# A change to a kernel

A Trainium2 kernel in raw Bass. Each change is traced through the code before it is run; then its result is given, and at the end why.

## The inputs

From the reference program:

~~~python
D_MODEL = 2048
BATCH = 1
SEQ = 256
DEPTH = 2
DEC_BATCH = 8
DEC_SEQ = 4
PAST_LEN = 2048
PAGE_SIZE = 128
N_MIXERS = 2
N_A_LAYERS = (DEPTH + 1) // 2
N_B_LAYERS = DEPTH // 2
A_HEADS = 8
A_DK = D_MODEL // (2 * A_HEADS)
A_DV = D_MODEL // A_HEADS
A_CHUNK = 64
B_EXPAND = 2
B_DINNER = B_EXPAND * D_MODEL
B_HEADDIM = 64
B_HEADS = B_DINNER // B_HEADDIM
B_GROUPS = 8
B_DSTATE = 128
B_DCONV = 4
B_CONV_DIM = B_DINNER + 2 * B_GROUPS * B_DSTATE
B_CHUNK = 128
D_FF = 5632
FFN_CONV = 3
EPS = 1e-6
kernel_name = 'hybrid_mlstm_mamba2_convffn_step'
F32 = jnp.float32
_drawn_inputs = setup_inputs
def setup_inputs(seed: int = 0) -> dict:
    key = jax.random.key(seed)
    ks = iter(jax.random.split(key, 48))
    def nrm(shape, scale):
        return scale * jax.random.normal(next(ks), shape, F32)
    a_cols = 2 * A_HEADS * A_DK + 2 * A_HEADS * A_DV + 2 * A_HEADS
    b_cols = B_DINNER + B_CONV_DIM + B_HEADS
    i_bias = nrm((N_A_LAYERS, A_HEADS), 0.1)
    f_bias = jnp.linspace(3.0, 6.0, A_HEADS, dtype=F32)[None] + nrm((N_A_LAYERS, A_HEADS), 0.1)
    dt0 = jnp.exp(jax.random.uniform(next(ks), (N_B_LAYERS, B_HEADS), F32, math.log(1e-3), math.log(1e-1)))
    b_dt_bias = dt0 + jnp.log(-jnp.expm1(-dt0))
    b_A_log = jnp.log(jax.random.uniform(next(ks), (N_B_LAYERS, B_HEADS), F32, 1.0, 16.0))
    return {
        'x_prompt': nrm((BATCH, SEQ, D_MODEL), 1.0),
        'x_sample': nrm((DEC_BATCH, DEC_SEQ, D_MODEL), 1.0),
        'state_mlstm_C': nrm((N_A_LAYERS, DEC_BATCH, A_HEADS, A_DK, A_DV), 0.3),
        'state_mlstm_n': nrm((N_A_LAYERS, DEC_BATCH, A_HEADS, A_DK), 0.3),
        'state_mlstm_m': nrm((N_A_LAYERS, DEC_BATCH, A_HEADS), 1.0),
        'state_ssm': nrm((N_B_LAYERS, DEC_BATCH, B_HEADS, B_HEADDIM, B_DSTATE), 0.5),
        'state_ssm_conv': nrm((N_B_LAYERS, DEC_BATCH, B_DCONV - 1, B_CONV_DIM), 1.0),
        'state_ffn_conv': nrm((DEPTH, DEC_BATCH, FFN_CONV - 1, 2 * D_FF), 1.0),
        'norm_mix': 1.0 + nrm((DEPTH, D_MODEL), 0.05),
        'norm_ffn': 1.0 + nrm((DEPTH, D_MODEL), 0.05),
        'norm_final': 1.0 + nrm((D_MODEL,), 0.05),
        'a_w_in': nrm((N_A_LAYERS, D_MODEL, a_cols), D_MODEL ** -0.5),
        'a_b_if': jnp.concatenate([i_bias, f_bias], axis=-1),
        'a_w_out': nrm((N_A_LAYERS, A_HEADS * A_DV, D_MODEL), (A_HEADS * A_DV) ** -0.5),
        'b_w_in': nrm((N_B_LAYERS, D_MODEL, b_cols), D_MODEL ** -0.5),
        'b_conv_w': nrm((N_B_LAYERS, B_DCONV, B_CONV_DIM), B_DCONV ** -0.5),
        'b_conv_b': nrm((N_B_LAYERS, B_CONV_DIM), 0.02),
        'b_dt_bias': b_dt_bias,
        'b_A_log': b_A_log,
        'b_D': 1.0 + nrm((N_B_LAYERS, B_HEADS), 0.1),
        'b_norm_w': 1.0 + nrm((N_B_LAYERS, B_DINNER), 0.05),
        'b_w_out': nrm((N_B_LAYERS, B_DINNER, D_MODEL), B_DINNER ** -0.5),
        'f_w_up': nrm((DEPTH, D_MODEL, 2 * D_FF), D_MODEL ** -0.5),
        'f_conv_w': nrm((DEPTH, FFN_CONV, 2 * D_FF), FFN_CONV ** -0.5),
        'f_conv_b': nrm((DEPTH, 2 * D_FF), 0.02),
        'f_w_down': nrm((DEPTH, D_FF, D_MODEL), D_FF ** -0.5),
    }
def setup_inputs(seed=0):
    import zlib
    import numpy as np
    out = dict(_drawn_inputs(seed))
    spreads = {}
    factors = {'f_conv_b': 3.875}
    for name, (base, spread) in spreads.items():
        noise = np.random.default_rng([zlib.crc32(name.encode()), seed]).standard_normal(out[name].shape)
        drawn = base * np.exp(spread * noise) if base else spread * noise
        out[name] = __import__('jax').numpy.asarray(drawn.astype(out[name].dtype))
    for name, factor in factors.items():
        out[name] = (out[name] * factor).astype(out[name].dtype)
    return out
~~~

## The kernel

This version passes the check below. Parts that the changes do not touch are left out, as marked.

~~~python
from contextlib import ExitStack
import numpy as np
import concourse.bass as bass
from concourse import mybir
F32 = mybir.dt.float32
F32R = mybir.dt.float32r
ACT = mybir.ActivationFunctionType
ALU = mybir.AluOpType
P = 128
D_MODEL = 2048
KT = D_MODEL // P
TP, NB, SL = 256, 8, 4
TS = NB * SL
T = TP + TS
# ... lines 15 to 24 left out
SC = TP + P + TS
# ... lines 26 to 37 left out
N_FHALF = 2 * FH + KT
N_BIN = N_F0 + 2 * N_FHALF + 1
# ... lines 40 to 51 left out
class Count:
    def __init__(self, base, *terms):
        self.base, self.terms = base, terms
    def plus(self, n):
        return Count(self.base + n, *self.terms)
    def times(self, n):
        return Count(self.base * n, *[(r, s * n) for r, s in self.terms])
# ... lines 59 to 65 left out
    def value(self):
# ... lines 67 to 70 left out
def wait(eng, sem, count):
    if isinstance(count, int):
        count = Count(count)
    if count.base <= 0:
        return
    eng.wait_ge(sem, count.value)
class Own:
    def __init__(self, eng, sem):
        self.eng, self.sem, self.n = eng, sem, 0
    def mark(self, ins):
        ins.then_inc(self.sem, 1)
        self.n += 1
    def sync(self):
        wait(self.eng, self.sem, self.n)
    def link(self, ins):
        self.mark(ins)
        self.sync()
def trunk(nc, d, o):
    with ExitStack() as ctx:
        def sb(name, shape, dt=F32, stack=ctx):
            return stack.enter_context(nc.sbuf_tensor(name, shape, dt))
        def sem(name):
# ... lines 93 to 99 left out
        ident = sb("ident", [P, P])
        mean_mat = sb("mean_mat", [P, P])
        future = sb("future", [P, SC])
# ... lines 103 to 108 stand in the diff
        b_normw = sb("b_normw", [P, 32, 1])
        b_skip = sb("b_skip", [P, 32, 1])
        b_small = sb("b_small", [64, 2])
        rstd = sb("rstd", [P, T])
        sumsq = sb("sumsq", [P, T])
        work = sb("work", [P, 2, T])
        with ExitStack() as st:
            ones = sb("ones", [P, P], F32, st)
            seg_drop = sb("seg_drop", [8, T], F32, st)
# ... lines 118 to 150 left out
        with ExitStack() as st:
            b_out_hi = sb("b_out_hi", [P, KT, T], F32R, st)
            b_out_lo = sb("b_out_lo", [P, KT, T], F32R, st)
            b_io = sb("b_io", [P, 2, 10, T], F32, st)
            b_sT = sb("b_sT", [P, NB, P], F32, st)
            b_s = sb("b_s", [P, NB, P], F32, st)
            b_sp = sb("b_sp", [P, P], F32, st)
            b_old = sb("b_old", [P, 6, NB * 3], F32, st)
# ... lines 159 to 168 stand in the diff
            b_sel = sb("b_sel", [P, 2, P], F32R, st)
            b_cb = sb("b_cb", [P, SC], F32, st)
            b_dec = sb("b_dec", [P, 2, SC], F32, st)
            b_bt = sb("b_bt", [P, 3, P], F32, st)
            b_x3 = sb("b_x3", [3 * TS, P], F32R, st)
            b_b3 = sb("b_b3", [3 * TS, P], F32R, st)
# ... lines 175 to 183 stand in the diff
        raw_landed = [sem("raw_landed0"), sem("raw_landed1")]
        w_high, w_low, chunk_done, proj_taken, res_added = map(sem, (
            "w_high", "w_low", "chunk_done", "proj_taken", "res_added"))
        consts_in, norm_w_in, y_ready, y_stored = map(sem, (
            "consts_in", "norm_w_in", "y_ready", "y_stored"))
        x_in = [sem(f"x_in{n}") for n in range(4)]
        act_own, dve_own, pool_own, pool_passed, pe_passed = map(sem, (
            "act_own", "dve_own", "pool_own", "pool_passed", "pe_passed"))
        squared, sq_added, mean_ready, var_ready, root_ready = map(sem, (
            "squared", "sq_added", "mean_ready", "var_ready", "root_ready"))
        hn_hi_ready, hn_lo_ready, rstd_ready = map(sem, (
            "hn_hi_ready", "hn_lo_ready", "rstd_ready"))
        a_n_in, ga_exp, ga_onep, ga_ln, ga_logs, ga_rows, ga_turned, ga_done = map(sem, (
            "a_n_in", "ga_exp", "ga_onep", "ga_ln", "ga_logs", "ga_rows", "ga_turned", "ga_done"))
        a_sel_ready, a_scores, a_kv0, a_dlog, a_dexp, a_kv0_tok, a_probs, a_v1, a_v1_tok, a_vmask = map(sem, (
            "a_sel_ready", "a_scores", "a_kv0", "a_dlog", "a_dexp", "a_kv0_tok", "a_probs", "a_v1", "a_v1_tok",
            "a_vmask"))
        a_num, a_htmp, a_hhi, a_hlo, a_cupd, a_cadd, a_cp_ready = map(sem, (
            "a_num", "a_htmp", "a_hhi", "a_hlo", "a_cupd", "a_cadd", "a_cp_ready"))
        a_c_in, a_c_out = [sem("a_c_in0"), sem("a_c_in1")], [sem("a_c_out0"), sem("a_c_out1")]
        a_cp_out, a_nm_out, a_steps, a_otanh, a_klow = map(sem, (
            "a_cp_out", "a_nm_out", "a_steps", "a_otanh", "a_klow"))
        f_old_in, f_prefix, f_tap0, f_tap1, f_conved, f_gated, f_silu, f_prod, f_ahi, f_alo, f_kept, f_new_out = map(sem, (
            "f_old_in", "f_prefix", "f_tap0", "f_tap1", "f_conved", "f_gated", "f_silu", "f_prod", "f_ahi", "f_alo",
            "f_kept", "f_new_out"))
        gb_exp, gb_onep, gb_ln, gb_logs, gb_rows, gb_turned, gb_done, gb_high, gb_low = map(sem, (
            "gb_exp", "gb_onep", "gb_ln", "gb_logs", "gb_rows", "gb_turned", "gb_done", "gb_high", "gb_low"))
        b_old_in, b_prefix, b_tap0, b_taps, b_conved, b_tanh, b_silu, b_kept, b_new_out, b_ztanh, b_zready = map(sem, (
            "b_old_in", "b_prefix", "b_tap0", "b_taps", "b_conved", "b_tanh", "b_silu", "b_kept", "b_new_out",
            "b_ztanh", "b_zready"))
# ... lines 214 to 219 stand in the diff
        b_s_in, b_sT_in, b_s_out, b_sp_out, b_steps, b_xhigh, b_xlow, b_blow = map(sem, (
            "b_s_in", "b_sT_in", "b_s_out", "b_sp_out", "b_steps", "b_xhigh", "b_xlow", "b_blow"))
        def packed(ap):
            return ap[:, TP:T].rearrange("p (b l) -> p b l", l=SL)
        def f_samples(ap):
            return ap[:, TP + 2:FP].rearrange("p (b l) -> p b l", l=SL + 2)
# ... lines 226 to 232 stand in the diff
        block = ctx.enter_context(nc.Block())
        @block.sync
        def _(sp):
            def load(c, src, cols):
                wait(sp, w_low, c.plus(-1))
                sp.dma_start(w_raw[:, c.base % 2, 0:cols], src).then_inc(raw_landed[c.base % 2], 16)
# ... lines 239 to 283 left out
        def _(pe):
            def gemm(c, bank, hi, lo, tiles, first=True, last=True, each=None, at=0, done=True):
                wait(pe, w_low, c.plus(1))
                s, out = c.base % 2, ps[:, bank, 0:T]
                for k, t in enumerate(tiles):
                    if each is not None:
                        each(k)
                    col = slice((at + k) * P, (at + k + 1) * P)
# ... lines 292 to 297 left out
            def mm(out, lhs, rhs, start=True, stop=True):
                return nc.tensor.matmul(out, lhs, rhs, start=start, stop=stop, skip_group_check=True)
# ... lines 300 to 402 left out
            def ffn(layer, c0, n0, ea0, ed0, k):
                norm(k)
                with pe.Fori(0, 2) as h:
                    with pe.Fori(0, FH // 2) as i:
                        for j in range(4):
                            wait(pe, proj_taken, Count(ea0 + j - 3, (h, 2 * FH), (i, 4)))
# ... lines 409 to 426 left out
            def gate_columns_b():
                pe.wait_ge(gb_rows, 1)
                for n, row in enumerate((0, 1, 2)):
# ... lines 430 to 442 stand in the diff
                    turn_blocks(M1, bT)
                    for k in range(4):
                        turn(ps[:, M2, k * P:(k + 1) * P], b_io[:, p, 2 + k, 0:P])
                        m = turn(ps[:, M3, k * P:(k + 1) * P], b_io[:, p, 2 + k, P:TP])
                    m.then_inc(b_cbx, 1)
                if j in (1, 3, 5, 7):
                    k = (j - 1) // 2
                    if j == 1:
                        wait(pe, b_xt_out, u.plus(1))
                        for n in range(4):
                            m = turn(ps[0:TS, M2, n * P:(n + 1) * P], b_io[:, p, 2 + n, TP:T])
                        m.then_inc(b_xs, 1)
                        wait(pe, b_cbx_out, u.plus(1))
                    else:
# ... lines 457 to 481 stand in the diff
                    for half in range(2):
                        mm(ps[:, M0 + half, :], b_x3[:], b_bm[:, 4 * half:4 * half + 4, :])
# ... lines 484 to 494 stand in the diff
                    gemm(c.plus(j), (N_BIN + 10 * p + j) % 4, hn_hi, hn_lo, range(KT))
                    if mixed is not None:
# ... lines 497 to 499 left out
                if mixed is None:
                    pe.wait_ge(gb_done, 1)
                    pe.wait_ge(gb_low, 1)
# ... lines 503 to 522 left out
        def _(act):
            own = Own(act, act_own)
            A = nc.scalar.activation
            def split(c, cols=CH):
                wait(act, raw_landed[c.base % 2], c.half().plus(1).times(16))
                wait(act, chunk_done, c.plus(-1))
                A(w_hi[:, c.base % 2, 0:cols], w_raw[:, c.base % 2, 0:cols], ACT.Copy).then_inc(w_high, 1)
            def norm(k):
                wait(act, var_ready, k + 1)
                A(rstd[:], rstd[:], ACT.Sqrt).then_inc(root_ready, 1)
            def input_high(k, t):
                A(hn_hi[:, t, :], x[:, t, :], ACT.Copy, scale=norm_w[:, k, t:t + 1] if isinstance(t, int)
                  else norm_w[:, k, bass.ds(t, 1)]).then_inc(hn_hi_ready, 1)
            def new_tile(buf, t, added, sq, k):
                wait(act, res_added, added)
                wait(act, sq_added, sq.plus(-1))
                A(work[:, buf, :], x[:, t.value, :], ACT.Square).then_inc(squared, 1)
# ... lines 540 to 599 left out
            def a_mix(u, p, j):
# ... lines 601 to 624 left out
                if j == 3:
                    for e in range(2):
                        wait(act, a_htmp, u.times(2).plus(e + 1))
                        A(a_out_hi[:, u.times(2).plus(e).value, :], a_h[:, e, :], ACT.Copy).then_inc(a_hhi, 1)
                if j == 4:
# ... lines 630 to 632 left out
                    A(a_cp[:], ps[:, M3, 0:A_DV], ACT.Copy).then_inc(a_cp_ready, 1)
# ... lines 634 to 654 left out
            def ffn(layer, c0, ea0, ed0, k):
                first = 2 * FT * layer
                def half(h):
                    last = layer == 1 and h == 1
                    def pair(i, par):
                        m = Count(first // 2 + par).add(h, FH).add(i, 2)
                        for j in range(2):
# ... lines 662 to 665 left out
                            if j == 1:
# ... lines 667 to 670 left out
                                A(packed(th), f_samples(gate)[:, :, 0:SL], ACT.Tanh).then_inc(f_gated, 1)
                            wait(act, proj_taken, n.plus(ea0 + 1))
                            w = lambda tap: f_conv[:, layer, n.value, tap:tap + 1]
                            A(f_u[:, s, 0:FP - 2], f_pad[:, s, 0:FP - 2], ACT.Identity, bias=w(3),
                              scale=w(0)).then_inc(f_tap0, 1)
                        wait(act, f_prod, m.plus(1))
                        A(act_hi[:, Count(par).add(i, 2).value, :], f_act[:, par, :], ACT.Copy).then_inc(f_ahi, 1)
# ... lines 678 to 685 left out
            ffn(0, C_F0, EA_F0, ED_F0, 1)
            split(Count(C_BGATE + 2))
            norm(2)
# ... lines 689 to 706 stand in the diff
                    src = ps[:, M1 if n < 2 else M2, 192 * (n % 2):192 * (n % 2) + 192].rearrange(
# ... lines 708 to 714 stand in the diff
                wait(act, proj_taken, u.times(10).plus(EA_BIN + j + 1))
                n = u.times(6).plus(j)
                if j < 6:
                    wait(act, b_silu, n)
                    w = lambda tap: b_conv[:, n.value, tap:tap + 1]
                    A(b_u[:, 0:BP - 3], b_pad[:, j % 2, 0:BP - 3], ACT.Identity, bias=w(4), scale=w(0)).then_inc(b_tap0, 1)
                else:
# ... lines 722 to 725 left out
                    A(b_th[:, 0:T], b_io[:, p, j, :], ACT.Tanh, scale=0.5).then_inc(b_ztanh, 1)
# ... lines 727 to 732 left out
            def b_mix(u, p, j):
                if j == 1:
                    wait(act, b_cbx, u.plus(1))
                    wait(act, b_wts, u.times(4))
                    wait(act, b_yst, u.times(8))
                    wait(act, b_bmask, u)
                    A(b_cb[:, 0:TP + P], ps[:, M0, 0:TP + P], ACT.Copy)
                    A(b_cb[0:TS, TP + P:SC], ps[0:TS, M0, TP + P:SC], ACT.Copy)
                    A(b_bt[:, 0:2, :], ps[:, M1, 0:2 * P].rearrange("p (b e) -> p b e", b=2), ACT.Copy)
                    for n in (0, 2):
                        A(b_b3[n * TS:(n + 1) * TS, :], ps[0:TS, M1, 2 * P:3 * P], ACT.Copy)
# ... lines 744 to 749 stand in the diff
                    A(b_x3[0:TS, :], b_xw[0:TS, 2, :], ACT.Copy)
                    A(b_x3[TS:2 * TS, :], b_xw[0:TS, 2, :], ACT.Copy).then_inc(b_xhigh, 1)
                if j in (3, 5, 7, 9):
                    k = (j - 3) // 2
                    n = u.times(4).plus(k)
                    wait(act, b_yst, n.times(2).plus(2))
                    wait(act, b_sp_out, n.times(16))
                    A(b_sp[:], ps[:, M3, 0:P], ACT.Copy).then_inc(b_spr, 1)
                    wait(act, b_yg, n.plus(1))
                    A(b_io[:, p, 2 + k, :], b_io[:, p, 6 + k, :], ACT.Square).then_inc(b_gsq, 1)
            def b_group_norm(u, p):
                wait(act, b_gvar, u.plus(1))
                A(b_r[:], b_r[:], ACT.Sqrt).then_inc(b_groot, 1)
                for k in range(4):
                    wait(act, b_gn, u.times(4).plus(k + 1))
                    A(b_out_hi[:, b_place(u, p) + k, :], work[:, k % 2, :], ACT.Copy).then_inc(b_ghi, 1)
# ... lines 766 to 796 left out
        def _(dve):
            own = Own(dve, dve_own)
            V = nc.vector
            STT, TT, TS_ = V.scalar_tensor_tensor, V.tensor_tensor, V.tensor_scalar
            def split(c, cols=CH):
                wait(dve, w_high, c.plus(1))
                s = c.base % 2
                TT(w_lo[:, s, 0:cols], w_raw[:, s, 0:cols], w_hi[:, s, 0:cols].bitcast(F32), ALU.subtract).then_inc(w_low, 1)
            def norm(k):
                wait(dve, mean_ready, k + 1)
                TS_(rstd[:], ps[:, M0, 0:T], EPS, None, ALU.add).then_inc(var_ready, 1)
                wait(dve, root_ready, k + 1)
                V.reciprocal(rstd[:], rstd[:]).then_inc(rstd_ready, 1)
# ... lines 810 to 856 left out
            row = lambda n: a_rows[:, n, :]
# ... lines 858 to 976 left out
            def ffn(layer, c0, n0, ea0, k):
# ... lines 978 to 988 left out
                for s in range(4):
                    V.memset(f_pad[:, s, 0:2], 0.0).then_inc(f_conved, 1)
                norm(k)
                def half(h):
                    last = layer == 1 and h == 1
                    def pair(i, par):
                        m = Count(first // 2 + par).add(h, FH).add(i, 2)
                        for j in range(2):
# ... lines 997 to 1001 left out
                            src = ps[:, (c0 + s) % 4, 0:T]
                            TT(f_pad[:, s, 2:2 + TP], src[:, 0:TP], rstd[:, 0:TP], ALU.mult)
                            TT(f_samples(f_pad[:, s, :])[:, :, 2:], packed(src), packed(rstd), ALU.mult).then_inc(proj_taken, 1)
# ... lines 1005 to 1011 left out
                            wait(dve, proj_taken, n.plus(ea0 + 1))
# ... lines 1013 to 1022 left out
                        TT(packed(prod), packed(prod), f_samples(v)[:, :, 0:SL], ALU.mult).then_inc(f_prod, 1)
                        wait(dve, f_ahi, m.plus(1))
                        t = Count(par).add(i, 2).value
                        TT(act_lo[:, t, :], f_act[:, par, :], act_hi[:, t, :].bitcast(F32), ALU.subtract).then_inc(f_alo, 1)
# ... lines 1027 to 1033 left out
            dve.wait_ge(f_new_out, 16)
            wait(dve, mean_ready, 3)
            for s in range(2):
# ... lines 1037 to 1046 stand in the diff
                    TS_(brow(3), brow(2), 1.0, None, ALU.add).then_inc(gb_onep, 1)
                    dve.wait_ge(gb_onep, 1)
                    own.link(TS_(brow(0), brow(3), -1.0, None, ALU.add))
                    own.link(TT(brow(0), brow(2), brow(0), ALU.subtract))
                    own.link(V.reciprocal(brow(2), brow(3)))
                    own.link(TT(brow(0), brow(0), brow(2), ALU.mult))
                if j == 6:
# ... lines 1054 to 1066 stand in the diff
                wait(dve, chunk_done, c.plus(j + 1))
                src = ps[:, (N_BIN + 10 * p + j) % 4, 0:T]
                if j < 6:
                    wait(dve, b_prefix, u.times(6).plus(j + 1))
                    TT(b_pad[:, j % 2, 3:3 + TP], src[:, 0:TP], rstd[:, 0:TP], ALU.mult)
                    TT(b_samples(b_pad[:, j % 2, :])[:, :, 3:], packed(src), packed(rstd), ALU.mult).then_inc(proj_taken, 1)
                else:
                    TT(b_io[:, p, j, :], src, rstd[:], ALU.mult).then_inc(proj_taken, 1)
            def b_post(u, p, j):
                n = u.times(6).plus(j)
                if j < 6:
                    wait(dve, proj_taken, u.times(10).plus(EA_BIN + j + 1))
# ... lines 1079 to 1081 left out
                    STT(out, pad[:, 1:BP - 2], w(1), out, ALU.mult, ALU.add).then_inc(b_taps, 1)
                    wait(dve, b_taps, n.times(2).plus(1))
                    STT(out, pad[:, 2:BP - 1], w(2), out, ALU.mult, ALU.add).then_inc(b_taps, 1)
                    wait(dve, b_taps, n.times(2).plus(2))
                    STT(out, pad[:, 3:BP], w(3), out, ALU.mult, ALU.add).then_inc(b_conved, 1)
                    wait(dve, b_tanh, n.plus(1))
                    STT(b_io[:, p, j, 0:TP], b_th[:, 0:TP], 1.0, b_u[:, 0:TP], ALU.add, ALU.mult)
                    STT(packed(b_io[:, p, j, :]), b_samples(b_th)[:, :, 0:SL], 1.0, b_samples(b_u)[:, :, 0:SL], ALU.add,
                        ALU.mult).then_inc(b_silu, 1)
# ... lines 1091 to 1097 stand in the diff
            def heads(ap):
                return ap.rearrange("p (h e) -> p h e", e=64)
            def b_mix(u, p, j):
                uv = u.value
                if j == 1:
# ... lines 1103 to 1108 stand in the diff
                    wait(dve, b_cbx_out, u.plus(1))
                    TT(b_b3[TS:2 * TS, :], b_bt[0:TS, 2, :], b_b3[0:TS, :].bitcast(F32), ALU.subtract).then_inc(b_blow, 1)
                if j == 2:
                    wait(dve, b_xs, u.plus(1))
                    TT(heads(b_xdt[0:TS, 2, :]), heads(ps[0:TS, M2, :]),
                       b_dtc[0:TS, uv, 2, :].unsqueeze(2).to_broadcast([TS, 8, 64]), ALU.mult).then_inc(b_xs_out, 1)
                if j in (2, 4, 6, 8):
                    k = (j - 2) // 2
# ... lines 1117 to 1124 stand in the diff
                        STT(b_dec[:, e, TP:TP + P], ps[:, M0 + e, P:TP], col(1, P), future[:, TP:TP + P], ALU.subtract, ALU.max)
                        m = STT(b_dec[0:TS, e, TP + P:SC], ps[0:TS, M0 + e, TP:T], col(2, TS), future[0:TS, TP + P:SC],
                                ALU.subtract, ALU.max)
                    m.then_inc(b_dlog, 1)
            def b_weights(u, j):
                if j in (2, 4, 6, 8):
# ... lines 1131 to 1133 left out
                    TT(b_dec[:], b_dec[:], b_cb[:].unsqueeze(1).to_broadcast([P, 2, SC]), ALU.mult).then_inc(b_wts, 1)
                    wait(dve, b_xhigh, n.plus(1))
                    TT(b_x3[2 * TS:3 * TS, :], b_xw[0:TS, 2, :], b_x3[0:TS, :].bitcast(F32), ALU.subtract).then_inc(b_xlow, 1)
            def b_outputs(u, p, j):
                if j in (3, 5, 7, 9):
# ... lines 1139 to 1148 stand in the diff
                    wait(dve, b_decayed, n.plus(1))
                    for half in range(2):
                        s = b_s[:, 4 * half:4 * half + 4, :]
                        TT(s, s, ps[:, M0 + half, :].rearrange("p (b n) -> p b n", b=4), ALU.add).then_inc(b_sadd, 1)
            def b_group_norm(u, p):
# ... lines 1154 to 1160 stand in the diff
                        wait(dve, b_glo, n.plus(-1))
                    STT(work[:, k % 2, :], b_io[:, p, 6 + k, :], b_normw[:, n.value, 0:1], b_r[:], ALU.mult,
                        ALU.mult).then_inc(b_gn, 1)
                    wait(dve, b_ghi, n.plus(1))
                    t = b_place(u, p) + k
                    TT(b_out_lo[:, t, :], work[:, k % 2, :], b_out_hi[:, t, :].bitcast(F32),
                       ALU.subtract).then_inc(b_glo, 1)
            def b_group(u, p, c, mixed):
                for j in range(10):
# ... lines 1170 to 1179 left out
                        b_outputs(mixed, 1 - p, j + 1)
                    b_post(u, p, j)
                    if mixed is None:
# ... lines 1183 to 1188 stand in the diff
            b_group(Count(1), 1, Count(C_BIN + 10), Count(0))
            with dve.Fori(0, 2) as i:
                for n in range(2):
# ... lines 1192 to 1210 left out
            for t in range(KT):
                STT(x[:, t, :], x[:, t, :], norm_w[:, 4, t:t + 1], rstd[:], ALU.mult, ALU.mult).then_inc(y_ready, 1)
        @block.gpsimd
        def _(pool):
            G = nc.gpsimd
            own = Own(pool, pool_own)
            def until(sem, count):
                wait(pool, sem, count)
                if isinstance(count, Count) and count.terms:
                    pool.sem_inc(pool_passed, 1)
            def add_square(r, buf):
                until(squared, r.plus(1))
                until(sq_added, r)
                G.tensor_tensor(sumsq[:], sumsq[:], work[:, buf, :], ALU.add).then_inc(sq_added, 1)
# ... lines 1225 to 1237 left out
            def a_mix(u, p, j):
                if j == 0:
                    until(a_v1, u)
                    G.tensor_copy(a_sel[:], ident[0:8, bass.ds(u.value, 1)].to_broadcast([8, P])).then_inc(a_sel_ready, 1)
                if j == 1 and not (u.base == A_HEADS - 1 and not u.terms):
                    nxt = u.plus(1)
                    until(a_c_out[1 - p], nxt.half().times(16))
                    pool.dma_start(a_c[:, 1 - p, :, :], d["a_c"][nxt.value]).then_inc(a_c_in[1 - p], 16)
# ... lines 1246 to 1256 left out
            def head(u, p):
# ... lines 1258 to 1267 left out
            def ffn(layer, k):
# ... lines 1269 to 1281 left out
                def half(h):
                    with pool.Fori(0, FH // 2) as i:
                        for s in range(4):
# ... lines 1285 to 1290 left out
                            G.tensor_copy(f_new[:, n.value, 2:].rearrange("p (b k) -> p b k", k=2),
                                          pad[:, :, SL:SL + 2]).then_inc(f_kept, 1)
# ... lines 1293 to 1300 left out
            def load_state(n):
                pool.dma_start(b_sT[:], d["b_sT"][n.value]).then_inc(b_sT_in, 16)
# ... lines 1303 to 1309 left out
            def b_post(u, p, j):
# ... lines 1311 to 1318 left out
                G.tensor_copy(b_new[:, j, 3:].rearrange("p (b k) -> p b k", k=3), pad[:, :, SL:SL + 3]).then_inc(b_kept, 1)
                if j == 5:
                    until(b_prefix, n.plus(1))
                    if u.base < B_GROUPS - 1:
                        pool.dma_start(b_old[:], d["b_old"][u.plus(1).value]).then_inc(b_old_in, 16)
                    until(b_kept, n.plus(1))
                    pool.dma_start(o["bconv"][u.value], b_new[:]).then_inc(b_new_out, 16)
            def b_mix(u, p, j):
                uv = u.value
                def select(k):
                    n = u.times(4).plus(k)
                    until(b_rowsr, n)
                    G.tensor_copy(b_sel[:], head_ident[:, bass.ds(u.times(8).plus(2 * k).value, 2)].unsqueeze(2)
                                  .to_broadcast([P, 2, P])).then_inc(b_selr, 1)
                if j == 0:
                    select(0)
                if j == 1:
                    until(b_cbx_out, u.plus(1))
                    until(b_blow, u.plus(1))
                    G.tensor_tensor(b_bm[:], b_b3[:].bitcast(F32).unsqueeze(1).to_broadcast([3 * TS, NB, P]),
                                    in_batch[:].unsqueeze(2).to_broadcast([3 * TS, NB, P]), ALU.mult).then_inc(b_bmask, 1)
                if j in (2, 4, 6, 8):
                    k = (j - 2) // 2
                    n = u.times(4).plus(k)
                    ch = slice(k * P, (k + 1) * P)
# ... lines 1344 to 1351 left out
                    if k < 3:
                        select(k + 1)
# ... lines 1354 to 1361 stand in the diff
                    n = u.times(4).plus(k)
                    until(b_sadd, n.plus(1).times(2))
# ... lines 1364 to 1369 stand in the diff
                if mixed is not None:
                    b_mix(mixed, 1 - p, 0)
# ... lines 1372 to 1399 left out
def kernel(**inputs):
# ... lines 1401 to 1445 left out
    seg_drop = np.zeros((8, T), np.float32)
    seg_drop[:, starts] = -BIG
    ssm = a["state_ssm"][0].reshape(NB, 32, P, P)
    ins = {
        "x": tiles(x).astype(np.float32, copy=False),
        "ident": np.eye(P, dtype=np.float32),
        "mean_mat": np.full((P, P), 1.0 / D_MODEL, np.float32),
# ... lines 1453 to 1458 stand in the diff
        "f_conv": np.moveaxis(tiles(gate_value(f_tapb)), 1, 2),
        "b_conv": tiles(conv_by_group(b_tapb)),
# ... lines 1461 to 1503 left out
    return tuple(np.ascontiguousarray(v) for v in out)
~~~

## The check

Each version is built for the chip and then run in the instruction-level simulator with its race detector on. The run must end, and the outputs must be finite and agree with the reference within bounds. A version can fail by a data race, a semaphore race, a deadlock, NaN or inf, wrong values, a read of memory that it has not written, or a refusal by the build. The simulator fills memory that was never written with NaN and refuses most reads of bytes that still belong to an earlier tile. The race detector takes semaphore waits and drains, with what follows from them, as order. Queue order serves between TensorE's matmuls and transposes, except in the row-tile case below; on another engine it does not order a compute instruction's write after an earlier compute instruction's read, whatever the distance. It also counts as data races, when nothing orders them, two engines on one PSUM bank and 32-partition quadrant, reads included; two matmuls from different row tiles of one tiling mode into one bank and quadrant; and two Pool instructions in which different Q7 cores both read or both write the same 16 partitions, the cores being counted from each operand's start partition. A wait on an engine's compute instruction covers its earlier compute instructions. Most reads of SBUF or PSUM bytes last written under another tensor's name are refused, padding included.

## Change 1, to the kernel above

~~~diff
--- before.py
+++ after.py
@@ -103,6 +103,7 @@
         seg_keep = sb("seg_keep", [64, T])
         in_batch = sb("in_batch", [3 * TS, NB])
         head_ident = sb("head_ident", [P, 64])
+        fold = sb("fold", [P, TS])
         norm_w = sb("norm_w", [P, 5, KT])
         f_conv = sb("f_conv", [P, 2, 2 * FT, 4])
         b_conv = sb("b_conv", [P, 48, 5])
@@ -159,10 +160,11 @@
             b_new = sb("b_new", [P, 6, (1 + NB) * 3], F32, st)
             b_pad = sb("b_pad", [P, 2, BP], F32, st)
             b_u = sb("b_u", [P, BP], F32, st)
-            b_yi = sb("b_yi", [P, TS], F32, st)
-            b_rows = sb("b_rows", [64, 3, T], F32, st)
+            b_rows = sb("b_rows", [P, 3, T], F32, st)
             b_nac2 = sb("b_nac2", [P, T], F32R, st)
-            b_rsum = sb("b_rsum", [64, TS + 1], F32, st)
+            b_amp = sb("b_amp", [64, 1], F32, st)
+            b_fade = sb("b_fade", [P, 32, NB], F32, st)
+            b_eas = sb("b_eas", [P, 64], F32, st)
             b_nac = sb("b_nac", [P, B_GROUPS, 3, 8], F32, st)
             b_dtc = sb("b_dtc", [P, B_GROUPS, 3, 8], F32, st)
             b_end = sb("b_end", [P, B_GROUPS, 3, 8], F32, st)
@@ -175,9 +177,13 @@
             b_bm = sb("b_bm", [3 * TS, NB, P], F32R, st)
             b_xdt = sb("b_xdt", [P, 3, 4 * P], F32, st)
             b_xw = sb("b_xw", [P, 3, P], F32, st)
-            b_ea = sb("b_ea", [P, TS], F32, st)
         a_h, a_em, b_r = work, sumsq, sumsq
         b_tmp = b_xdt[0:64, 0:2, 0:T]
+        b_ea4 = b_xdt[0:64, 0, 0:P].rearrange("p (j t) -> p j t", j=4)
+        b_spread = b_xdt[0:64, 1, 0:64 * NB]
+        b_cm = b_rows[:, 1, :].rearrange("p (b x) -> p b x", x=TS + SL)
+        b_cm_of = [b_rows[:, 1, TS * b:TS * (b + 1)] for b in range(NB)]
+        b_ys = b_rows[:, 2, 0:P]
         b_th = work[:, :, :].rearrange("p a t -> p (a t)")[:, 0:BP]
         ps = ctx.enter_context(nc.psum_tensor("ps", [P, 8, 512], F32))
         M0, M1, M2, M3 = 4, 5, 6, 7
@@ -214,6 +220,8 @@
         b_cbx, b_cbx_out, b_xt_out, b_xs, b_xs_out, b_bmask, b_selr, b_rowsr, b_dlog, b_dexp, b_wts, b_xwr = map(sem, (
             "b_cbx", "b_cbx_out", "b_xt_out", "b_xs", "b_xs_out", "b_bmask", "b_selr", "b_rowsr", "b_dlog", "b_dexp",
             "b_wts", "b_xwr"))
+        gb_faded, gb_spread, b_cmr, b_yraw, b_ysr, b_gsum = map(sem, (
+            "gb_faded", "gb_spread", "b_cmr", "b_yraw", "b_ysr", "b_gsum"))
         b_yst, b_decayed, b_sadd, b_spr, b_yg, b_gsq, b_gms, b_gvar, b_groot, b_gn, b_ghi, b_glo = map(sem, (
             "b_yst", "b_decayed", "b_sadd", "b_spr", "b_yg", "b_gsq", "b_gms", "b_gvar", "b_groot", "b_gn", "b_ghi",
             "b_glo"))
@@ -226,7 +234,8 @@
         def b_samples(ap):
             return ap[:, TP + 3:BP].rearrange("p (b l) -> p b l", l=SL + 3)
         CONSTS = [(ident, "ident"), (mean_mat, "mean_mat"), (ones, "ones"), (future, "future"), (seg_keep, "seg_keep"),
-                  (seg_drop, "seg_drop"), (in_batch, "in_batch"), (head_ident, "head_ident"), (f_conv, "f_conv"),
+                  (seg_drop, "seg_drop"), (in_batch, "in_batch"), (head_ident, "head_ident"), (fold, "fold"),
+                  (f_conv, "f_conv"),
                   (b_conv, "b_conv"), (b_normw, "b_normw"), (b_skip, "b_skip"), (b_small, "b_small"),
                   (a_small, "a_small")]
         N_CONSTS = 16 * len(CONSTS)
@@ -430,13 +439,17 @@
                     for b in range(3):
                         w = P if b < 2 else TS
                         m = nc.tensor.transpose(ps[0:w, M1 if n < 2 else M2, 192 * (n % 2) + 64 * b:192 * (n % 2) + 64 * b + 64],
-                                                b_rows[:, row, b * P:b * P + w], ident[0:64, 0:64])
-                m.then_inc(gb_turned, 1)
+                                                b_rows[0:64, row, b * P:b * P + w], ident[0:64, 0:64])
+                pe.wait_ge(gb_faded, 1)
+                nc.tensor.transpose(ps[:, M2, 192:256], b_xdt[0:64, 0, 0:P], ident[0:64, 0:64])
+                pe.wait_ge(gb_spread, 1)
+                mm(ps[:, M3, :], mean_mat[0:64, :], b_spread).then_inc(gb_turned, 1)
             def b_mix(u, p, j):
                 bT, cT = b_io[:, p, 0, :], b_io[:, p, 1, :]
                 if j == 0:
                     wait(pe, b_silu, u.plus(1).times(6))
                     wait(pe, b_gvar, u)
+                    wait(pe, b_ysr, u.times(4))
                     wait(pe, b_sadd, u.times(8))
                     wait(pe, b_spr, u.times(4))
                     score_blocks(M0, bT, cT)
@@ -457,25 +470,28 @@
                         wait(pe, b_sadd, u.times(8).plus(2 * k))
                     wait(pe, b_selr, u.times(4).plus(k + 1))
                     mm(ps[:, M0, 0:T], b_sel[:, 0, :], b_nac2[:])
-                    mm(ps[:, M1, 0:T], b_sel[:, 1, :], b_nac2[:])
-                    one_head = b_sel[0:64, :, :].bitcast(F32)
-                    mm(ps[0:64, M1, T:T + TS], one_head[:, 0, 0:64], b_rsum[:, 0:TS])
-                    mm(ps[64:P, M1, T:T + TS], one_head[:, 1, 0:64], b_rsum[:, 0:TS]).then_inc(b_rowsr, 1)
+                    mm(ps[:, M1, 0:T], b_sel[:, 1, :], b_nac2[:]).then_inc(b_rowsr, 1)
+                    wait(pe, b_cmr, u.plus(1))
+                    wait(pe, b_ysr, u.times(4).plus(k))
+                    wait(pe, b_sT_in, u.times(4).plus(k + 1).times(16))
+                    for b in range(NB):
+                        g = b % 4
+                        m = mm(ps[TS * g:TS * (g + 1), M3, P:2 * P], b_cm_of[b], b_sT[:, b, :], b < 4, b >= 4)
+                    m.then_inc(b_yraw, 1)
                 if j in (2, 4, 6, 8):
                     k = (j - 2) // 2
-                    ch = slice(k * P, (k + 1) * P)
                     wait(pe, b_wts, u.times(4).plus(k + 1))
                     wait(pe, b_xs_out, u.plus(1))
                     wait(pe, b_yg, u.times(4).plus(k))
-                    wait(pe, b_sT_in, u.times(4).plus(k + 1).times(16))
-                    for b in range(NB):
-                        mm(ps[:, M2, T + SL * b:T + SL * (b + 1)], b_sT[:, b, :], cT[:, TP + SL * b:TP + SL * (b + 1)])
-                    for e in range(2):
-                        rows, hc = slice(64 * e, 64 * (e + 1)), slice(k * P + 64 * e, k * P + 64 * (e + 1))
+                    wait(pe, b_ysr, u.times(4).plus(k + 1))
+                    halves = [(slice(64 * e, 64 * (e + 1)), slice(k * P + 64 * e, k * P + 64 * (e + 1))) for e in range(2)]
+                    for e, (rows, hc) in enumerate(halves):
                         mm(ps[rows, M2, 0:TP], b_xdt[:, 0, hc], b_dec[:, e, 0:TP], True, False)
+                    for e, (rows, hc) in enumerate(halves):
                         mm(ps[rows, M2, P:TP], b_xdt[:, 1, hc], b_dec[:, e, TP:TP + P], False, False)
-                        m = mm(ps[rows, M2, TP:T], b_xdt[0:TS, 2, hc], b_dec[0:TS, e, TP + P:SC], False, True)
-                    m.then_inc(b_yst, 1)
+                    for e, (rows, hc) in enumerate(halves):
+                        mm(ps[rows, M2, TP:T], b_xdt[:, 2, hc], b_dec[:, e, TP + P:SC], False, False)
+                    mm(ps[:, M2, TP:T], b_ys, fold[:], False, True).then_inc(b_yst, 1)
                     wait(pe, b_xlow, u.times(4).plus(k + 1))
                     wait(pe, b_bmask, u.plus(1))
                     wait(pe, b_spr, u.times(4).plus(k))
@@ -484,11 +500,11 @@
                     mm(ps[:, M3, 0:P], b_xw[:, 0, :], b_bt[:, 0, :], True, False)
                     mm(ps[:, M3, 0:P], b_xw[:, 1, :], b_bt[:, 1, :], False, True).then_inc(b_yst, 1)
                 if j == 9:
+                    wait(pe, b_gsum, u.plus(1).times(2))
+                    wait(pe, b_yg, u.plus(1).times(4))
+                    mm(ps[:, M2, 0:T], mean_mat[:], b_io[:, p, 2, :], True, False)
                     wait(pe, b_gsq, u.plus(1).times(4))
-                    wait(pe, b_yg, u.plus(1).times(4))
-                    for k in range(4):
-                        m = mm(ps[:, M2, 0:T], mean_mat[:], b_io[:, p, 2 + k, :], k == 0, k == 3)
-                    m.then_inc(b_gms, 1)
+                    mm(ps[:, M2, 0:T], mean_mat[:], b_io[:, p, 5, :], False, True).then_inc(b_gms, 1)
             def b_group(u, p, c, mixed):
                 for j in range(10):
                     wait(pe, proj_taken, u.times(10).plus(EA_BIN + j - 3))
@@ -689,18 +705,19 @@
             def gates_b(j):
                 if j == 5:
                     wait(act, proj_taken, EA_BGATE + 1)
-                    own.link(A(b_rows[:, 1, :], b_rows[:, 1, :], ACT.Identity, bias=b_small[:, 0:1]))
-                    A(b_rsum[:, TS:TS + 1], b_small[:, 1:2], ACT.Exp)
-                    own.link(A(b_tmp[:, 0, :], b_rows[:, 1, :], ACT.Abs))
-                    A(b_rows[:, 2, :], b_tmp[:, 0, :], ACT.Exp, scale=-1.0).then_inc(gb_exp, 1)
+                    own.link(A(b_rows[0:64, 1, :], b_rows[0:64, 1, :], ACT.Identity, bias=b_small[:, 0:1]))
+                    A(b_amp[:], b_small[:, 1:2], ACT.Exp)
+                    own.link(A(b_tmp[:, 0, :], b_rows[0:64, 1, :], ACT.Abs))
+                    A(b_rows[0:64, 2, :], b_tmp[:, 0, :], ACT.Exp, scale=-1.0).then_inc(gb_exp, 1)
                 if j == 6:
                     act.wait_ge(gb_onep, 1)
                     A(b_tmp[:, 1, :], b_tmp[:, 0, :], ACT.Ln).then_inc(gb_ln, 1)
                 if j == 8:
                     act.wait_ge(gb_logs, 1)
-                    A(b_nac2[0:64, :], b_rows[:, 0, :], ACT.Copy).then_inc(gb_high, 1)
-                    A(b_rows[:, 2, :], b_rows[:, 2, :], ACT.Exp, scale=-1.0)
-                    A(b_rsum[:, 0:TS], b_rows[:, 0, TP:T], ACT.Exp, scale=-1.0).then_inc(gb_rows, 1)
+                    A(b_nac2[0:64, :], b_rows[0:64, 0, :], ACT.Copy).then_inc(gb_high, 1)
+                    A(b_rows[0:64, 2, :], b_rows[0:64, 2, :], ACT.Exp, scale=-1.0).then_inc(gb_rows, 1)
+                    A(b_ea4, b_rows[0:64, 0, TP:T].unsqueeze(1).to_broadcast([64, 4, TS]), ACT.Exp,
+                      scale=-1.0).then_inc(gb_faded, 1)
             def gate_columns_b():
                 act.wait_ge(gb_turned, 1)
                 for n, col in enumerate((b_nac, b_dtc, b_end)):
@@ -708,7 +725,12 @@
                         "p (b g h) -> p g b h", b=3, g=B_GROUPS)
                     for b in range(3):
                         w = P if b < 2 else TS
-                        m = A(col[0:w, :, b, :], src[0:w, :, b, :], ACT.Copy)
+                        A(col[0:w, :, b, :], src[0:w, :, b, :], ACT.Copy)
+                A(b_eas[:], ps[:, M2, 192:256], ACT.Copy)
+                for e in range(2):
+                    rows = slice(64 * e, 64 * (e + 1))
+                    m = A(b_fade[rows, :, :], ps[rows, M3, :].rearrange("p (m e b) -> p e m b", e=2, b=NB)[:, e, :, :],
+                          ACT.Copy, scale=float(D_MODEL))
                 m.then_inc(gb_done, 1)
                 act.wait_ge(gb_done, 1)
             def b_first_tap(u, p, j):
@@ -744,6 +766,14 @@
                     A(b_bt[0:TS, 2, :], ps[0:TS, M1, 2 * P:3 * P], ACT.Copy).then_inc(b_cbx_out, 1)
                 if j in (2, 4, 6, 8):
                     k = (j - 2) // 2
+                    n = u.times(4).plus(k)
+                    wait(act, b_yraw, n.plus(1))
+                    wait(act, b_yst, n.times(2))
+                    for e in range(2):
+                        head = n.times(2).plus(e).value
+                        col = slice(head, head + 1) if isinstance(head, int) else bass.ds(head, 1)
+                        m = A(b_ys[:, 64 * e:64 * (e + 1)], ps[:, M3, P + 64 * e:P + 64 * (e + 1)], ACT.Copy, scale=b_eas[:, col])
+                    m.then_inc(b_ysr, 1)
                     wait(act, b_dlog, u.times(4).plus(k + 1))
                     A(b_dec[:], b_dec[:], ACT.Exp, scale=-1.0).then_inc(b_dexp, 1)
                     wait(act, b_xwr, u.times(4).plus(k + 1))
@@ -1037,10 +1067,11 @@
                 V.memset(b_pad[:, s, 0:3], 0.0).then_inc(b_conved, 1)
             V.memset(b_cb[:], 0.0)
             V.memset(b_dec[:], 0.0)
+            V.memset(b_xdt[:, 2, :], 0.0)
             split(Count(C_BGATE + 2))
             norm(2)
-            TT(b_rows[:, 1, :], ps[0:64, (N_BIN - 1) % 4, 0:T], rstd[0:64, :], ALU.mult).then_inc(proj_taken, 1)
-            brow = lambda n: b_rows[:, n, :] if n < 3 else b_tmp[:, n - 3, :]
+            TT(b_rows[0:64, 1, :], ps[0:64, (N_BIN - 1) % 4, 0:T], rstd[0:64, :], ALU.mult).then_inc(proj_taken, 1)
+            brow = lambda n: b_rows[0:64, n, :] if n < 3 else b_tmp[:, n - 3, :]
             def gates_b(j):
                 if j == 5:
                     dve.wait_ge(gb_exp, 1)
@@ -1054,13 +1085,16 @@
                     dve.wait_ge(gb_ln, 1)
                     own.link(TT(brow(4), brow(4), brow(0), ALU.add))
                     own.link(STT(brow(1), brow(1), 0.0, brow(4), ALU.max, ALU.add))
-                    own.link(TS_(brow(4), brow(1), b_rsum[:, TS:TS + 1], None, ALU.mult))
+                    own.link(TS_(brow(4), brow(1), b_amp[:], None, ALU.mult))
                     own.link(V.tensor_tensor_scan(brow(0), seg_keep[:], brow(4), 0.0, ALU.mult, ALU.add))
                 if j == 9:
                     dve.wait_ge(gb_high, 1)
-                    TT(b_nac2[64:P, :], b_rows[:, 0, :], b_nac2[0:64, :].bitcast(F32), ALU.subtract).then_inc(gb_low, 1)
+                    TT(b_nac2[64:P, :], b_rows[0:64, 0, :], b_nac2[0:64, :].bitcast(F32), ALU.subtract).then_inc(gb_low, 1)
+                    dve.wait_ge(gb_faded, 1)
+                    TT(b_spread.rearrange("p (h b) -> p h b", b=NB), head_ident[0:64, :].unsqueeze(2).to_broadcast([64, 64, NB]),
+                       b_ea4[:, 0, SL - 1:TS:SL].unsqueeze(1).to_broadcast([64, 64, NB]), ALU.mult).then_inc(gb_spread, 1)
                 if j == 7:
-                    own.link(TS_(b_rows[:, 2, 0:TP], b_rows[:, 0, 0:TP], -1.0, b_rows[:, 0, TP - 1:TP], ALU.mult, ALU.add))
+                    own.link(TS_(b_rows[0:64, 2, 0:TP], b_rows[0:64, 0, 0:TP], -1.0, b_rows[0:64, 0, TP - 1:TP], ALU.mult, ALU.add))
                     end = packed(brow(0))[:, :, SL - 1:SL].to_broadcast([64, NB, SL])
                     TT(packed(brow(2)), end, packed(brow(0)), ALU.subtract).then_inc(gb_logs, 1)
             def b_take(u, p, c, j):
@@ -1091,7 +1125,7 @@
                 else:
                     wait(dve, b_ztanh, u.times(4).plus(j - 6 + 1))
                     STT(b_io[:, p, j, :], b_th[:, 0:T], 1.0, b_io[:, p, j, :], ALU.add, ALU.mult).then_inc(b_zready, 1)
-            B_STEPS = 4 * 3 + 1
+            B_STEPS = 4 + 1
             def b_link(u, k, ins):
                 ins.then_inc(b_steps, 1)
                 wait(dve, b_steps, u.times(B_STEPS).plus(k))
@@ -1103,6 +1137,7 @@
                     wait(dve, b_cbx, u.plus(1))
                     wait(dve, b_xwr, u.times(4))
                     wait(dve, b_yst, u.times(8))
+                    V.tensor_copy(b_cm[:, :, 0:SL], packed(b_io[:, p, 1, :])).then_inc(b_cmr, 1)
                     TT(heads(b_xdt[:, 0, :]), heads(ps[:, M2, :]), b_dtc[:, uv, 0, :].unsqueeze(2).to_broadcast([P, 8, 64]), ALU.mult)
                     TT(heads(b_xdt[:, 1, :]), heads(ps[:, M3, :]), b_dtc[:, uv, 1, :].unsqueeze(2).to_broadcast([P, 8, 64]),
                        ALU.mult).then_inc(b_xt_out, 1)
@@ -1117,8 +1152,6 @@
                     n = u.times(4).plus(k)
                     wait(dve, b_rowsr, n.plus(1))
                     wait(dve, b_yst, n.times(2))
-                    wait(dve, b_decayed, n)
-                    V.tensor_copy(b_ea[:], ps[:, M1, T:T + TS])
                     for e in range(2):
                         col = lambda b, w: b_nac[0:w, uv, b, 2 * k + e:2 * k + e + 1]
                         STT(b_dec[:, e, 0:TP], ps[:, M0 + e, 0:TP], col(0, P), future[:, 0:TP], ALU.subtract, ALU.max)
@@ -1139,10 +1172,8 @@
                     k = (j - 3) // 2
                     n = u.times(4).plus(k)
                     wait(dve, b_yst, n.times(2).plus(1))
-                    b_link(u, 3 * k + 1, TT(b_yi[:], ps[:, M2, T:T + TS], b_ea[:], ALU.mult))
                     y = b_io[:, p, 2 + k, :]
-                    b_link(u, 3 * k + 2, STT(y, b_io[:, p, 2 + k, :], b_skip[:, n.value, 0:1], ps[:, M2, 0:T], ALU.mult, ALU.add))
-                    b_link(u, 3 * k + 3, TT(y[:, TP:T], y[:, TP:T], b_yi[:], ALU.add))
+                    b_link(u, k + 1, STT(y, b_io[:, p, 2 + k, :], b_skip[:, n.value, 0:1], ps[:, M2, 0:T], ALU.mult, ALU.add))
                     wait(dve, b_zready, n.plus(1))
                     TT(b_io[:, p, 6 + k, :], y, b_io[:, p, 6 + k, :], ALU.mult).then_inc(b_yg, 1)
                     wait(dve, b_yst, n.times(2).plus(2))
@@ -1154,7 +1185,7 @@
                 wait(dve, b_gms, u.plus(1))
                 TS_(b_r[:], ps[:, M2, 0:T], EPS, None, ALU.add).then_inc(b_gvar, 1)
                 wait(dve, b_groot, u.plus(1))
-                b_link(u, 13, V.reciprocal(b_r[:], b_r[:]))
+                b_link(u, 5, V.reciprocal(b_r[:], b_r[:]))
                 for k in range(4):
                     n = u.times(4).plus(k)
                     if k > 1:
@@ -1183,6 +1214,7 @@
                         gates_b(j)
                 if mixed is None:
                     dve.wait_ge(gb_done, 1)
+                    own.link(V.memset(b_rows[:, 1, :], 0.0))
                 else:
                     b_group_norm(mixed, 1 - p)
             b_group(Count(0), 0, Count(C_BIN), None)
@@ -1354,8 +1386,7 @@
                     until(b_s_out, n.times(16))
                     pool.dma_start(b_s[:], d["b_s"][n.value]).then_inc(b_s_in, 16)
                     until(b_s_in, n.plus(1).times(16))
-                    until(b_dlog, n.plus(1))
-                    dec = b_ea[:].rearrange("p (b l) -> p b l", l=SL)[:, :, SL - 1:SL].to_broadcast([P, NB, P])
+                    dec = b_fade[:, n.value, :].unsqueeze(2).to_broadcast([P, NB, P])
                     G.tensor_tensor(b_s[:], b_s[:], dec, ALU.mult).then_inc(b_decayed, 1)
                 if j in (3, 5, 7, 9):
                     k = (j - 3) // 2
@@ -1364,6 +1395,10 @@
                     pool.dma_start(o["ssm_s"][n.value], b_s[:]).then_inc(b_s_out, 16)
                     if not (u.base == B_GROUPS - 1 and k == 3):
                         load_state(n.plus(1))
+                    if k in (1, 2):
+                        until(b_gsq, n.plus(1))
+                        until(b_gsum, u.times(2).plus(k - 1))
+                        G.tensor_tensor(b_io[:, p, 2, :], b_io[:, p, 2, :], b_io[:, p, 2 + k, :], ALU.add).then_inc(b_gsum, 1)
                     until(b_spr, n.plus(1))
                     pool.dma_start(o["ssm_p"][n.value], b_sp[:]).then_inc(b_sp_out, 16)
             def b_group(u, p, mixed):
@@ -1453,6 +1488,7 @@
         "ones": np.ones((P, P), np.float32),
         "future": future, "seg_keep": seg_keep, "seg_drop": seg_drop,
         "in_batch": np.tile(ss // SL == np.arange(NB)[None, :], (3, 1)).astype(np.float32),
+        "fold": np.tile(np.eye(TS, dtype=np.float32), (4, 1)),
         "head_ident": np.tile(np.eye(64, dtype=np.float32), (2, 1)),
         "norm_w": np.moveaxis(tiles(np.concatenate([a["norm_mix"][0:1], a["norm_ffn"][0:1], a["norm_mix"][1:2],
                                                     a["norm_ffn"][1:2], a["norm_final"][None]])), 1, 2),
~~~

### Trace

1. Hunks in order.
- New const `fold` [128,32], loaded through CONSTS.
- `b_rows` grows to 128 partitions; `b_amp`, `b_fade`, `b_eas` are new; `b_yi`, `b_rsum`, `b_ea` go.
- Aliases: `b_ea4`, `b_spread` in `b_xdt`; `b_cm`, `b_cm_of` in `b_rows` row 1; `b_ys` in row 2.
- Six new semaphores.
- PE gate columns: a transpose into M2 192:256 and a matmul into M3.
- PE odd j: eight matmuls into M3 columns 128:256. Even j: M2 group reordered, with a `fold` matmul. j==9: two matmuls.
- ACT: gates, `b_eas`/`b_fade` copies, `b_ys` copies out of M3.
- DVE: memsets, `b_spread`, `b_cm` copy, `B_STEPS` 5, the `b_decayed` wait removed.
- Pool: decay from `b_fade`, square sums on `b_gsum`.

2. Gate phase. ACT writes `b_ea4` (`b_xdt[0:64,0,0:128]`, over `b_tmp` row 0) after `gb_logs`, which follows all DVE reads of `b_tmp` and, through `gb_ln`, ACT's own Ln read. `b_spread` overwrites `b_tmp` row 1, last read by the linked scan. PE waits `gb_faded`, then `gb_spread`; ACT waits `gb_turned`. `mean_mat[0:64]` times `D_MODEL` sums over heads, so M3 column h*8+b holds the end decay of head h = 2m+e, matching `(m e b)`. `b_eas` row (j,t) is the decay of token t, four times over. Pool's first `b_fade` read: `select(0)` needs no wait, but at j==1 `until(b_cbx_out)` is an ACT instruction later than `gb_done`. Ordered.

3. `b_cm` layout. T = 288 = 8 × 36. Block b writes columns 36b..36b+3; window `b_cm_of[b]` is 32b..32b+31, so its own tokens sit at offset 4b. Does block b-1 leak in? It ends at 36b-33, below 32b for b ≤ 7. Block b+1 starts at 36b+36, above 32b+31. For b=7: 252..255 inside 224..255. The memset of row 1 follows `gb_done` and is linked, so the rest is zero. Rewrite for group u waits `b_yst >= 8u`, later on PE than all `b_yraw` matmuls of group u-1. The source `b_io[:,p,1]` is covered by `b_cbx`, which follows `b_silu`.

4. Accumulation in M3. b=0..3 start on quadrants 0..3; the Trainium skill, PSUM — Partial Sum Buffer, states that a first matmul clears bits only over its bank and the quadrants it writes, so groups in different quadrants are independent. b=4..7 add. All use K=128, one row tile. The later `mm(ps[:, M3, 0:P], ..., True, False)` clears bits after ACT has read, since PE waits `b_ysr >= 4u+k+1` first.

5. M2 group. Both halves start on 0:256 in disjoint quadrants; TP:T first overwrites (bits clear), then `fold` adds. `b_xdt[:,2]` partitions 32..127 were memset; `b_dec[32:, e, TP+P:SC]` is memset and then passes through Exp and a product with zero `b_cb`, finite. `b_ys.T @ fold` sums four quadrants per token. Values look consistent.

6. Is M3 free when the eight new matmuls write it at k=0? At j==0 PE runs `turn(ps[:, M3, k*P:(k+1)*P], ...)`, and DVE reads all of M3 before `b_xt_out`. PE at j==1 does `wait(pe, b_xt_out, u.plus(1))`. Closed for k=0.

7. Is M3 free at k ≥ 1? The same page states that two engines on one bank and quadrant collide even at disjoint columns. ACT reads M3 in `A(b_sp[:], ps[:, M3, 0:P], ACT.Copy).then_inc(b_spr, 1)`. Run u=0:
- PE j=2 (k=0): writes M3 0:128, `b_yst` reaches 2.
- ACT j=3 (k=0): waits `b_yst >= 2`, reads M3 0:128 on all four quadrants, `b_spr` becomes 1.
- PE j=3 (k=1): writes M3 128:256 on all four quadrants. It needs `b_spr >= 1` or something that follows it.

Its waits, one by one:
- `b_sadd >= 2k = 2`: DVE `b_outputs` k=0, which waits `b_yst` 1 and 2, `b_zready`, `b_decayed`. This is DVE's reading of M0/M1; the printed waits do not name `b_spr` or `b_gsq`.
- `b_selr >= 2`: Pool `select(1)` in its j==2 block, before Pool's `until(b_spr, n.plus(1))` of j==3.
- `b_cmr >= 1`: from j==1.
- `b_ysr >= 1`: ACT's j==2 copy, earlier than the `b_sp` copy.
- `b_sT_in >= 32`: the DMA from `load_state(n.plus(1))`, issued in Pool's j==3 block after `until(b_sadd, ...)` and before `until(b_spr, n.plus(1))`. For k=0 the `b_gsq` wait is skipped and in any case comes after the load.

None covers the copy directly. The printed `wait(pe, b_spr, u.times(4).plus(k))` stands only in the even-j block, after the new matmuls.

8. Could the projection stream order it? PE runs `wait proj_taken`, `gemm(c.plus(j))`, then the mix step; the gemm waits `w_low`, which follows ACT's `split` for that chunk. DVE calls `b_outputs(mixed, 1-p, j+1)` in iteration j, so PE's mix j pairs with engine steps j+1. ACT's `b_mix` j==3 therefore sits about iteration 2, waiting on PE's mix j=2. PE's mix j=3 follows gemm 3, which waits `w_low >= c+4`. ACT's split of chunk c+3 waits `chunk_done >= c+2`, that is gemm 1, so it can be and for overlap normally is issued ahead, before the copy that depends on the end of PE's mix j=2. The ACT loop body (lines 766 to 796) and `b_group` on PE (497 to 499) are left out, so the position of that split is not shown. `b_zready` for n=0 follows ACT's Tanh of an earlier group, long before. On the printed lines no chain reaches from `b_spr` to the matmuls.

The mitigating fact is timing only: a whole gemm lies between, which the detector does not take as order.

9. Remaining places. ACT's `b_ys` read of M3 waits `b_yraw >= n+1`; its overwrite of `b_ys` waits `b_yst >= 2n`, after the previous `fold` matmul. At j==0 PE waits `b_ysr >= 4u` before turning into M3. Removed `b_decayed` wait guarded `b_ea` only; `b_outputs` keeps its own. Removed `until(b_dlog)` on Pool guarded the same buffer.

10. `b_gsum`. k=1: waits `b_gsq >= 4u+2`, `b_gsum >= 2u`; k=2: `b_gsq >= 4u+3`, `b_gsum >= 2u+1`. PE waits 2(u+1), then `b_gsq >= 4(u+1)` for slot 5. Slots 2+3+4 plus 5 give four squares. Slot 2 as x was read by PE before `b_xs` and by DVE before `b_yg`. No cycle: ACT's `b_sp_out` wait for k+1 needs Pool past `b_gsq` of k, already issued. `b_link` counts 1..4 and 5 match `B_STEPS` 5.

11. Space grows by `b_fade` 1024, `b_eas` 256, `fold` 128, less about 390 bytes; small, total cannot be formed. The output at partition 96 is a listed tile position.

12. Weighing. Values and counts hold. The one open fault is the PE write into M3 128:256 at k ≥ 1 against ACT's read of M3 0:128, same bank and quadrants, with no printed order; it should first be met at u=0, k=1. The doubt is whether the unprinted split order closes it through `w_low`. Forecast: a PSUM bank race.

Verdict before the run: it fails with a data race (chance of passing: 27 in 100).

### Result

The version failed with a data race.

~~~text
PsumBankConflict: PSUM bank conflict (core 0): PE WRITE(ps) and the earlier Activation READ(ps) both use PSUM bank 7, partitions 0-31, and nothing orders them: the earlier instruction is Activation instruction #784 and engine PE is only synchronized with Activation instructions through #783.
Prior Instruction I-10056 : ACT Activation wait:S[b_yst]>=2 out=[dt.float32@b_sp_set:[[128, 128], [1, 128]]] in=[dt.float32@ps_set+3584:[[4096, 128], [1, 128]], 0, 1, 0] func=ActivationFunctionType.Copy  update:S[b_spr]++1
Current Instruction I-4194 :  PE Matmult wait:S[b_sT_in]>=32 out=[dt.float32@ps_set+3712:[[4096, 32], [1, 128]]] in=[dt.float32@b_sT_set:[[1024, 128], [1, 128]], dt.float32@b_rows_set+288:[[864, 128], [1, 32]]] start_tensor_calc=True stop_tensor_calc=False tile_size=(128, 32) tile_position=(0, 0) 
~~~

## Trying a fix

Step 7 found this fault. ACT #784, the `b_sp` copy waiting `b_yst>=2`, reads bank 7 (`M3`, offset 3584) unordered. The PE matmul waiting `b_sT_in>=32` is k=1, b=0, writing offset 3712, column 128. Step 8's doubt falls: PE knows Activation only through #783.

~~~diff
--- before.py
+++ after.py
@@ -474,4 +474,5 @@
                     wait(pe, b_cmr, u.plus(1))
                     wait(pe, b_ysr, u.times(4).plus(k))
+                    wait(pe, b_spr, u.times(4).plus(k))
                     wait(pe, b_sT_in, u.times(4).plus(k + 1).times(16))
                     for b in range(NB):
~~~

`b_spr >= 4u+k` is reached by the copy of slot k-1, which needs `b_yst` only from the preceding even block, so no cycle shows on the printed lines. The same count is already waited one step later, and the next increment follows PE's next state matmul, so it is safe. No space changes. The remaining risk is a second fault in the new gate, `b_cm` or square-sum lines that this race hid. Chance of passing: 83 in 100.

The patched version passed the check.

The run confirms that a `b_spr` wait before the eight matmuls orders them behind the `b_sp` copy; the patched version was not run on a chip. The patch cures the fault and keeps the whole change. It gives up the overlap of those matmuls with that copy. The forecast names only `b_yst` for the copy, which also has `wait(act, b_sp_out, n.times(16))`; that store closes no cycle either. The `b_ysr` wait beside the new one is now redundant, and the printed lines show no other place to mend.

## Why change 1 failed

The rule comes from the Trainium skill, PSUM — Partial Sum Buffer: two engines on one bank and quadrant collide even at disjoint columns. In the earlier kernel odd j wrote nothing to M3, and the printed M3 writes followed `b_spr` waits at even j and at j == 0.

By that page a chip raises `PSUM_COLLISION` and a colliding reader mostly gets wrong data when the accesses overlap; a gemm likely separates them often, but for n ≥ 1 the copy waits on the `b_sp_out` store, which can delay it (not run).

The trace in hindsight. Steps 7 and 8 decided it: step 7 set the new write against the `b_sp` copy, tested the waits before it one by one, and placed the first meeting at u=0, k=1.

Step 8 rested on left-out lines and a guess about where ScalarE issues `split`. The result settles that doubt: no chain through `w_low` orders the copy before the matmuls. The trace named no second fault, and none showed. The patched version differs in one added wait, so the value and count reasoning of steps 2 to 5, 9 and 10 held in the simulator.

To carry over. When a change places new matmul output in unused columns of a PSUM bank that another engine already reads or writes, list every access of each other engine to that bank and quadrant. Check that each one is ordered before or after the new matmul, by a wait or by what follows from one, and not only the accesses to the matmul's own columns.
